# A change to a kernel

A Trainium2 kernel in Tile. Each change is traced through the code before it is run; then its result is given, and at the end why.

## The inputs

From the reference program:

~~~python
D_MODEL = 1024
BATCH = 1
SEQ = 512
DEPTH = 2
PLE_DIM = 256
HEAD_DIM = 64
N_Q_HEADS = 16
N_KV_HEADS = 4
Q_PER_KV = N_Q_HEADS // N_KV_HEADS
WINDOW = 128
BLOCK = 128
ROPE_THETA = 10000.0
ATT_Q = N_Q_HEADS * HEAD_DIM
ATT_KV = N_KV_HEADS * HEAD_DIM
RW_HEADS = 16
RW_HEAD = 64
RW_DIM = RW_HEADS * RW_HEAD
DECAY_RANK = 64
ICLR_RANK = 64
GATE_RANK = 160
RW_SHIFT_COLS = 3 * RW_DIM + DECAY_RANK + ICLR_RANK + GATE_RANK
D_IN = ATT_Q + 2 * ATT_KV + RW_SHIFT_COLS + 2 * D_MODEL
FFN_DIM = 2816
CONV_W = 3
NORM_EPS = 1e-6
GN_EPS = 64e-5
kernel_name = 'hybrid_swa_sink_rwkv7_convffn_ple'
_drawn_inputs = setup_inputs
def setup_inputs(seed: int = 0) -> dict:
    key = jax.random.key(seed)
    ks = iter(jax.random.split(key, 40))
    def nrm(shape, scale):
        return jax.random.normal(next(ks), shape, jnp.float32) * scale
    def gain(n):
        return 1.0 + nrm((DEPTH, n), 0.05)
    L = DEPTH
    return {
        'x': nrm((BATCH, SEQ, D_MODEL), 1.0),
        'p': nrm((DEPTH, BATCH, SEQ, PLE_DIM), 1.0),
        'positions': jnp.broadcast_to(jnp.arange(SEQ, dtype=jnp.int32)[None], (BATCH, SEQ)),
        'norm_mix_pre': gain(D_MODEL),
        'w_in': nrm((L, D_MODEL, D_IN), D_MODEL ** -0.5),
        'att_sinks': nrm((L, N_Q_HEADS), 0.5),
        'w_o_att': nrm((L, ATT_Q, D_MODEL), ATT_Q ** -0.5),
        'rw_mu': jax.random.uniform(next(ks), (L, RW_SHIFT_COLS), jnp.float32),
        'rw_w0': nrm((L, RW_DIM), 0.5),
        'rw_w2': nrm((L, DECAY_RANK, RW_DIM), DECAY_RANK ** -0.5),
        'rw_a0': nrm((L, RW_DIM), 0.5),
        'rw_a2': nrm((L, ICLR_RANK, RW_DIM), ICLR_RANK ** -0.5),
        'rw_g2': nrm((L, GATE_RANK, RW_DIM), GATE_RANK ** -0.5),
        'rw_k_k': 0.85 + nrm((L, RW_DIM), 0.1),
        'rw_k_a': 1.0 + nrm((L, RW_DIM), 0.1),
        'rw_r_k': nrm((L, RW_HEADS, RW_HEAD), 0.1),
        'rw_gn_w': gain(RW_DIM),
        'rw_gn_b': nrm((L, RW_DIM), 0.01),
        'w_o_rw': nrm((L, RW_DIM, D_MODEL), RW_DIM ** -0.5),
        'w_out': nrm((L, D_MODEL, D_MODEL), D_MODEL ** -0.5),
        'norm_mix_post': gain(D_MODEL),
        'norm_ffn_pre': gain(D_MODEL),
        'w_up': nrm((L, D_MODEL, 2 * FFN_DIM), D_MODEL ** -0.5),
        'conv_w': nrm((L, CONV_W, 2 * FFN_DIM), CONV_W ** -0.5),
        'conv_b': nrm((L, 2 * FFN_DIM), 0.01),
        'w_down': nrm((L, FFN_DIM, D_MODEL), FFN_DIM ** -0.5),
        'norm_ffn_post': gain(D_MODEL),
        'w_ple': nrm((L, PLE_DIM, D_MODEL), PLE_DIM ** -0.5),
        'w_ple_gate': nrm((L, D_MODEL, D_MODEL), D_MODEL ** -0.5),
        'norm_ple': gain(D_MODEL),
    }
def setup_inputs(seed=0):
    import zlib
    import numpy as np
    out = dict(_drawn_inputs(seed))
    spreads = {}
    factors = {'att_sinks': 4.558, 'rw_gn_b': 5.219, 'conv_b': 4.903}
    for name, (base, spread) in spreads.items():
        noise = np.random.default_rng([zlib.crc32(name.encode()), seed]).standard_normal(out[name].shape)
        drawn = base * np.exp(spread * noise) if base else spread * noise
        out[name] = __import__('jax').numpy.asarray(drawn.astype(out[name].dtype))
    for name, factor in factors.items():
        out[name] = (out[name] * factor).astype(out[name].dtype)
    return out
~~~

## The kernel

This version passes the check below. Parts that the changes do not touch are left out, as marked.

~~~python
from contextlib import ExitStack
import numpy as np
import concourse.bass as bass
import concourse.tile as tile
from concourse import mybir
from concourse._compat import with_exitstack
from concourse.masks import make_identity
F32 = mybir.dt.float32
F32R = mybir.dt.float32r
I32 = mybir.dt.int32
AF = mybir.ActivationFunctionType
ALU = mybir.AluOpType
AX = mybir.AxisListType
PSUM = bass.MemoryType.PSUM
DRAM = bass.MemoryType.DRAM
P = 128
T = 512
DM = 1024
KT = DM // P
C = 64
NC = T // C
NB = T // P
FF = 2816
FT = FF // P
NORM_EPS = 1e-6
GN_EPS = 64e-5
DECAY = float(np.exp(-0.5))
NEG = -1e30
RSQRT_SEED = 1597463007.0
V_NAMES = [
    ("pre", 8), ("post", 8), ("fpre", 8), ("fpost", 8), ("ple", 8),
    ("mu_r", 8), ("mu_k", 8), ("mu_v", 8), ("mu_wa", 1), ("mu_g", 2),
    ("w0", 8), ("a0", 8), ("k_k", 8), ("k_a", 8), ("r_k", 8), ("gn_w", 8), ("gn_b", 8),
    ("cw0", 44), ("cw1", 44), ("cw2", 44), ("cb", 44), ("sink", 16),
]
V_OFF = {}
# ... lines 37 to 40 left out
NV = _o
class Ctx:
    pass
class Trunk:
    def __init__(self, ctx, tc, a, out, L, dbg):
        self.tc, self.nc, self.a, self.out, self.L, self.dbg = tc, tc.nc, a, out, L, dbg or {}
        nc = self.nc
        self.nx = self.nw = 0
        self.cls = "x"
        self.lo_eng = nc.vector
        self.const = ctx.enter_context(tc.tile_pool(name="const", bufs=1))
        self.wpool = ctx.enter_context(tc.tile_pool(name="wpool", bufs=1))
        self.small = ctx.enter_context(tc.tile_pool(name="small", bufs=4))
        self.sp = ctx.enter_context(tc.tile_pool(name="spool", bufs=1))
        self.psm = ctx.enter_context(tc.tile_pool(name="psm", bufs=1, space=PSUM))
        self.pst = ctx.enter_context(tc.tile_pool(name="pst", bufs=2, space=PSUM))
        self.pss = ctx.enter_context(tc.tile_pool(name="pss", bufs=3, space=PSUM))
        self.dram = ctx.enter_context(tc.tile_pool(name="dram", bufs=1, space=DRAM))
        const = self.const
        self.ident = const.tile([P, P], F32, name="ident")
        make_identity(nc, self.ident)
        self.ones1 = const.tile([P, 1], F32, name="ones1")
        nc.vector.memset(self.ones1, 1.0)
    def constants(self):
        nc, const, ident = self.nc, self.const, self.ident
        self.blockones = const.tile([P, P], F32, name="blockones")
        nc.gpsimd.memset(self.blockones, 0.0)
        nc.gpsimd.memset(self.blockones[0:64, 0:64], 1.0)
        nc.gpsimd.memset(self.blockones[64:128, 64:128], 1.0)
        self.ind2 = const.tile([P, 2], F32, name="ind2")
        nc.gpsimd.memset(self.ind2, 0.0)
        nc.gpsimd.memset(self.ind2[0:64, 0:1], 1.0)
        nc.gpsimd.memset(self.ind2[64:128, 1:2], 1.0)
        self.smask = const.tile([P, T], F32, name="smask")
        nc.gpsimd.memset(self.smask, 1.0)
        nc.gpsimd.memset(self.smask.rearrange("p (c t) -> p c t", t=C)[:, :, 0:1], 0.0)
        self.amask = const.tile([P, P], F32, name="amask")
# ... lines 78 to 83 left out
        self.ST = [const.tile([P, 2, 2, 64], F32, name=f"ST{i}") for i in range(2)]
        for t_ in self.ST:
            nc.gpsimd.memset(t_, 0.0)
    def att_constants(self, ap):
        nc, ident = self.nc, self.ident
        self.perm = ap.tile([P, P], F32, name="perm")
# ... lines 90 to 93 left out
        self.tmask = ap.tile([P, 2 * P], F32, name="tmask")
# ... lines 95 to 97 left out
        nc.gpsimd.affine_select(out=self.tmask, in_=self.tmask, pattern=[[1, 2 * P]], base=-1,
                                channel_multiplier=-1, compare_op=ALU.is_ge, fill=NEG)
    def dump(self, name, ap, idx=None):
        if name in self.dbg:
            self.nc.sync.dma_start(self.dbg[name] if idx is None else self.dbg[name][idx], ap)
    def PM(self, cls="m"):
        if cls == "x":
            self.nx = (self.nx + 1) % 3
            cls = "mmf"[self.nx]
        return self.psm.tile([P, T], F32, name="p" + cls, tag="p" + cls, bufs={"m": 2, "f": 1}[cls])
    def PT(self, name="tp"):
        return self.pst.tile([P, T], F32, name=name, tag="tp")
    def PS(self, name="sc"):
        return self.pss.tile([P, T], F32, name=name, tag="sc")
    def dma(self, out, in_):
        return self.nc.sync.dma_start(out=out, in_=in_)
    def act(self, out, in_, func=AF.Copy, **kw):
        return self.nc.scalar.activation(out=out, in_=in_, func=func, **kw)
    def tt(self, out, in0, in1, op):
        return self.nc.vector.tensor_tensor(out=out, in0=in0, in1=in1, op=op)
    def ts(self, out, in0, s1, s2=None, op0=ALU.mult, op1=ALU.add):
        return self.nc.vector.tensor_scalar(out=out, in0=in0, scalar1=s1, scalar2=s2, op0=op0, **({} if s2 is None else {"op1": op1}))
    def stt(self, out, in0, s, in1, op0, op1):
        return self.nc.vector.scalar_tensor_tensor(out=out, in0=in0, scalar=s, in1=in1, op0=op0, op1=op1)
    def load_w(self, src, kn, width=P, cls="m"):
        if cls == "x":
            self.nw = (self.nw + 1) % 2
            cls = "mf"[self.nw]
        nb = {"m": (2, 3, 3), "f": (1, 2, 2)}[cls]
        w = self.wpool.tile([P, kn, width], F32, name="w", tag="w" + cls, bufs=nb[0])
        self.dma(w, src)
        wh = self.wpool.tile([P, kn, width], F32R, name="wh", tag="wh" + cls, bufs=nb[1])
        self.act(wh, w)
        wl = self.wpool.tile([P, kn, width], F32R, name="wl", tag="wl" + cls, bufs=nb[2])
        self.lo_eng.tensor_tensor(out=wl, in0=w, in1=wh.bitcast(F32), op=ALU.subtract)
        return wh, wl
    def split(self, src, hi, lo):
        self.act(hi, src)
        self.tt(lo, src, hi.bitcast(F32), ALU.subtract)
        return hi, lo
    def mm3(self, ps, lhs, rhs, start, stop):
        (wh, wl), (ah, al) = lhs, rhs
        mm = self.nc.tensor.matmul
        mm(ps, wh, ah, start=start, stop=False)
        mm(ps, wh, al, start=False, stop=False)
        mm(ps, wl, ah, start=False, stop=stop)
    def proj(self, src, act, width=P, cls=None):
        cls = cls or self.cls
        ps = self.PM(cls)
        n, k0 = len(act), 0
        while k0 < n:
            kn = min(4, n - k0)
            wh, wl = self.load_w(src[:, k0:k0 + kn, :], kn, width, cls)
            for k in range(kn):
                self.mm3(ps[:width], (wh[:, k], wl[:, k]), act[k0 + k], k0 + k == 0, k0 + k == n - 1)
            k0 += kn
        return ps
    def rsqrt(self, v, shape, name):
        y = self.small.tile(shape, F32, name=name + "y")
        self.ts(y.bitcast(I32), v.bitcast(I32), -0.5, RSQRT_SEED)
        t = self.small.tile(shape, F32, name=name + "t")
        for _ in range(3):
            self.tt(t, y, y, ALU.mult)
            self.stt(t, t, -0.5, v, ALU.mult, ALU.mult)
            self.stt(y, t, 1.5, y, ALU.add, ALU.mult)
        return y
    def rstd_bcast(self, acc, eps):
        nc = self.nc
        ps = self.PT("ssq")
        for b in range(NB):
            nc.tensor.matmul(ps[:, b:b + 1], acc[:, b * P:(b + 1) * P], self.ones1, start=b == 0, stop=b == NB - 1)
        v = self.small.tile([P, NB], F32, name="nv")
        self.ts(v, ps[:, 0:NB], 1.0 / DM, eps)
        y = self.rsqrt(v, [P, NB], "nr")
        pb = self.PT("rstd")
        for b in range(NB):
            nc.tensor.matmul(pb[:, b * P:(b + 1) * P], y[:, b:b + 1].broadcast_to([P, P]), self.ident, start=True, stop=True)
        return pb
    def sumsq(self, srcs, N):
        acc = N("acc")
        for i, s in enumerate(srcs):
            if i == 0:
                self.act(acc, s, AF.Square)
            else:
                q = N("sq")
                self.act(q, s, AF.Square)
                self.tt(acc, acc, q, ALU.add)
        return acc
    def pre_norm(self, xs, g, N, H):
        rs = self.rstd_bcast(self.sumsq(xs, N), NORM_EPS)
        res = []
        for k in range(KT):
            h = N("hn")
            self.stt(h, xs[k], g[:, k:k + 1], rs, ALU.mult, ALU.mult)
            res.append(self.split(h, H("hh", F32R), H("hl", F32R)))
        return res
    def post_norm(self, ys, g, eps, xs, N):
        rs = self.rstd_bcast(self.sumsq(ys, N), eps)
        for k in range(KT):
            self.stt(ys[k], ys[k], g[:, k:k + 1], rs, ALU.mult, ALU.mult)
            self.tt(xs[k], xs[k], ys[k], ALU.add)
    def dt(self, name, n=DM):
        return self.dram.tile([n, T], F32, name=name)
    @staticmethod
    def row(t, k):
        return t[k * P:(k + 1) * P, :]
    @staticmethod
    def alloc(pool, tag, bufs):
        def f(name, dt=F32):
            return pool.tile([P, T], dt, name=name, tag=tag, bufs=bufs)
        return f
    def load_vec(self, l):
        vec = self.const.tile([P, NV], F32, name="vec", bufs=1)
        self.dma(vec, self.a["vecs"][l])
        def vv(n):
            o, c = V_OFF[n]
            return vec[:, o:o + c]
        self.vv = vv
    def derived(self, n, s1, s2, name):
        t = self.const.tile([P, V_OFF[n][1]], F32, name=name, bufs=1)
        self.ts(t, self.vv(n), s1, s2)
        return t
    def shift(self, ps, n, col, t, parts=P):
        mu = self.vv("mu_" + n)[:parts, col:col + 1]
        self.act(t[:parts], ps[:parts], scale=self.om[n][:parts, col:col + 1])
        self.stt(t[:parts, 1:], ps[:parts, :T - 1], mu, t[:parts, 1:], ALU.mult, ALU.add)
        return t
    def trig(self, N, csd):
        nc = self.nc
        freq = self.const.tile([P, 2], F32, name="freq")
# ... lines 228 to 230 left out
        ang = N("ang")
        nc.vector.tensor_copy(out=ang, in_=posi)
        self.ts(ang, ang, freq[:, 0:1])
        c1 = 6.28125
        c2 = float(np.array(int(np.float32(2 * np.pi - c1).view(np.int32)) & ~0xFFF, np.int32).view(np.float32))
        c3 = float(np.float32(2 * np.pi - c1 - c2))
        for x, (off, add) in enumerate(((0.0, 0.0), (0.25, float(np.pi / 2)))):
            kr, ki, rr = N("kr"), N("ki", I32), N("rr")
            self.ts(kr, ang, float(1 / (2 * np.pi)), off)
            nc.vector.tensor_copy(out=ki, in_=kr)
            nc.vector.tensor_copy(out=kr, in_=ki)
            self.stt(rr, kr, -c1, ang, ALU.mult, ALU.add)
            self.stt(rr, kr, -c2, rr, ALU.mult, ALU.add)
            self.stt(rr, kr, -c3, rr, ALU.mult, ALU.add)
            if add:
                self.ts(rr, rr, add, op0=ALU.add)
            self.ts(rr, rr, 3.1415925, -3.1415925, ALU.min, ALU.max)
            self.act(rr, rr, AF.Sin)
            if x == 0:
                self.ts(rr, rr, freq[:, 1:2])
            self.dma(self.row(csd, x), rr)
    def lora(self, l, N, W):
        a, h = self.a, self.h
        wa = self.shift(self.proj(a["w_wa"][l], h), "wa", 0, N("wa"))
        self.act(wa[0:64], wa[0:64], AF.Tanh)
        self.wa = self.split(wa, W("wah", F32R), W("wal", F32R))
        sg = []
        for i, parts in enumerate((P, 32)):
            t = self.shift(self.proj(a["w_g1" if i == 0 else "w_g2"][l], h, width=parts), "g", i, N("sg"), parts)[:parts]
            self.act(t, t, AF.Tanh, scale=0.5)
            self.ts(t, t, 1.0, 0.5, ALU.add, ALU.mult)
            sg.append(self.split(t, N("sgh", F32R)[:parts], N("sgl", F32R)[:parts]))
        self.gd = self.dt(f"gd{l}")
        for j in range(8):
            gw = self.load_w(a["w_g"][l, j], 2)
            gp = self.PM()
            self.mm3(gp, (gw[0][:, 0], gw[1][:, 0]), sg[0], True, False)
            self.mm3(gp, (gw[0][0:32, 1], gw[1][0:32, 1]), sg[1], False, True)
            g = N("g")
            self.act(g, gp)
            self.dma(self.row(self.gd, j), g)
    def attention(self, l, ap, N, F):
        nc, a, h, small = self.nc, self.a, self.h, self.small
        Q, V, O = self.alloc(ap, "Q", 10), self.alloc(ap, "V", 2), self.alloc(ap, "O", 16)
        cosT, sinT = (self.alloc(ap, "cs", 2)(n) for n in ("cosT", "sinT"))
        self.dma(sinT, self.row(self.csd, 0))
        self.dma(cosT, self.row(self.csd, 1))
        def rope(ps):
            q, t = Q("q"), N("qs")
            self.act(q, ps)
            sw = self.PT("swap")
            nc.tensor.matmul(sw, self.perm, q, start=True, stop=True)
            self.tt(t, sw, sinT, ALU.mult)
            self.tt(q, q, cosT, ALU.mult)
            self.tt(q, q, t, ALU.add)
            return q
        kT = [rope(self.proj(a["w_k_att"][l, j], h)) for j in range(2)]
        vps = [self.PM() for _ in range(2)]
        for kq in range(4):
            wv = self.load_w(a["w_v_att"][l, :, kq * 2:(kq + 1) * 2, :], 2, 256)
            for tt in range(NB):
                o_ = vps[tt // 2][:, (tt % 2) * 256:(tt % 2 + 1) * 256]
                for k2 in range(2):
                    hh, hl = (x[:, tt * P:(tt + 1) * P] for x in h[kq * 2 + k2])
                    first = kq == 0 and k2 == 0 and tt % 2 == 0
                    last = kq == 3 and k2 == 1 and tt % 2 == 1
                    nc.tensor.matmul(o_, hh, wv[0][:, k2], start=first, stop=False)
                    nc.tensor.matmul(o_, hh, wv[1][:, k2], start=False, stop=False)
                    nc.tensor.matmul(o_, hl, wv[0][:, k2], start=False, stop=last)
        vt = [V("vt").rearrange("p (b x) -> p b x", b=2) for _ in range(2)]
        for i in range(2):
            self.act(vt[i], vps[i].rearrange("p (b x) -> p b x", b=2))
        qT = []
        oh, ol = [], []
        sink = self.vv("sink").rearrange("p (g i) -> p g i", g=2)
        for gp in range(2):
            for j in range(4):
                qT.append(rope(self.proj(a["w_q"][l, gp * 4 + j], h)))
                self.dump("qT", qT[-1], gp * 4 + j)
            oh.append([O("oh", F32R) for _ in range(4)])
            ol.append([O("ol", F32R) for _ in range(4)])
            for n in range(NB):
                self.attend(gp, n, qT, kT, vt, oh[gp], ol[gp], sink[:, gp], N)
# ... lines 314 to 325 left out
    def attend(self, gp, n, qT, kT, vt, oh, ol, sink, N):
        nc, small = self.nc, self.small
        kb = [n] if n == 0 else [n - 1, n]
        KW = P * len(kb)
        tm = self.tmask[:, P:] if n == 0 else self.tmask
        mx = small.tile([P, 8], F32, name="mx")
# ... lines 332 to 344 left out
        m_, nm, es, den, rec = (small.tile([P, 8], F32, name=x) for x in ("m_", "nm", "es", "den", "rec"))
# ... lines 346 to 374 left out
    def rwkv(self, l, rp):
        self.od = []
        R = Ctx()
        R.T = self.alloc(rp, "T", 7)
        R.U = self.alloc(rp, "U", 3)
        R.rp = rp
        self.bvd = self.dt(f"bvd{l}")
        R.yact = []
        for grp in range(4):
            self.rwkv_group(l, grp, R)
        return R
    def rwkv_prep(self, l, j, gi, R, X2, DC, ssp, nd):
        nc, a, h, vv, dv, rp = self.nc, self.a, self.h, self.vv, self.dv, R.rp
        NP_ = 32
# ... lines 389 to 391 left out
        def ch(t):
            return t.rearrange("p (c t) -> p c t", t=C)
# ... lines 394 to 398 left out
        self.act(th, xw, AF.Tanh, scale=0.5, bias=dv["w0h"][:, c1])
        xa = self.PM()
        self.mm3(xa, (wa2[0][64:128, 0], wa2[1][64:128, 0]), (self.wa[0][64:128], self.wa[1][64:128]), True, True)
        ta = Tm("tha")
        self.act(ta, xa, AF.Tanh, scale=0.5, bias=dv["a0h"][:, c1])
        self.ts(th, th, 1.0, op0=ALU.add)
        D, Di = Tm("D"), Tm("Di")
        nc.vector.tensor_tensor_scan(Di, self.smask, th, 0.0, op0=ALU.mult, op1=ALU.add)
        self.act(D, Di, AF.Exp, scale=-0.5 * DECAY)
        self.act(Di, Di, AF.Exp, scale=0.5 * DECAY)
        nc.gpsimd.tensor_copy(out=DC[:, gi], in_=ch(D)[:, :, C - 1])
        q.AR = rp.tile([P, NC, 2, C], F32, name="AR", tag="AR", bufs=4)
        av, rv = q.AR[:, :, 0, :], q.AR[:, :, 1, :]
        bk = [rp.tile([P, T], F32, name="bk", tag="bk", bufs=4) for _ in range(2)]
        def bkv(x, hf):
            return bk[hf].rearrange("p (c x t) -> p c x t", x=2, t=C)[:, :, x, :]
        sq = Tm("kksq")
        self.act(sq, k, AF.Square, scale=vv("k_k")[:, c1])
# ... lines 417 to 437 left out
        q.AM = [rp.tile([P, NC, P], F32, name="AM", tag="AM", bufs=8) for _ in range(2)]
        mb = self.amask.rearrange("p (o x) -> p o x", o=1).broadcast_to([P, 4, P])
        for hh in range(2):
            rows = slice(hh * 64, hh * 64 + 64)
            for hf in range(2):
                ap = self.PT("A")
                for c in range(4):
                    nc.tensor.matmul(ap[:, c * P:(c + 1) * P], bk[hf][rows, c * P:(c + 1) * P],
                                     q.AR[rows, hf * 4 + c].rearrange("p x t -> p (x t)"), start=True, stop=True)
                self.tt(q.AM[hh][:, hf * 4:hf * 4 + 4], ap.rearrange("p (c x) -> p c x", c=4), mb, ALU.mult)
            for b in range(2):
                o_ = b * NP_ + gi * 16 + hh * 8
                self.dma(nd[o_:o_ + 8].rearrange("c s t -> s c t"), q.AM[hh][b * 32:b * 32 + 32, :, b * 32:b * 32 + 32])
        q.bkT = []
        for hf in range(2):
            bkc = bk[hf].rearrange("p (c x) -> p c x", x=P)
            nc.gpsimd.tensor_tensor(out=bkc, in0=bkc, op=ALU.mult,
                                    in1=DC[:, gi, hf * 4:hf * 4 + 4].rearrange("p (c o) -> p c o", o=1).broadcast_to([P, 4, P]))
            tp = self.PT("bkT")
            for c in range(4):
                nc.tensor.transpose(tp[:, c * P:(c + 1) * P], bkc[:, c], self.ident)
            t = rp.tile([P, 4, P], F32, name="bkT", tag="bkT", bufs=6)
            self.act(t, tp.rearrange("p (c x) -> p c x", c=4))
            q.bkT.append(t)
        v = self.shift(self.proj(a["w_v"][l, j], h), "v", j, Tm("v"))
        bon = self.PT("bonus")
        nc.tensor.matmul(bon, self.blockones, r, start=True, stop=True)
        vp = self.PT("vT")
        for c in range(4):
            nc.tensor.transpose(vp[:, c * P:(c + 1) * P], v[:, c * P:(c + 1) * P], self.ident)
        for par in range(2):
            self.act(X2[64:128, :, par, gi].rearrange("p c h x -> p c (h x)"),
                     vp[par * 64:par * 64 + 64].rearrange("p (c x) -> p c x", c=4))
        self.tt(v, bon, v, ALU.mult)
        self.dma(self.row(self.bvd, j), v)
        return q
    def rwkv_inverse(self, l, grp, R, pairs, ssp, nd):
        nc, rp, small = self.nc, R.rp, self.small
        G, NP_ = 2, 32
        zd = self.dram.tile([2 * NP_, 32, 32], F32, name=f"zd{l}_{grp}")
        ud = self.dram.tile([NP_, 32, 32], F32, name=f"ud{l}_{grp}")
        Z = [rp.tile([P, 2 * NC, 64], F32, name="Z", tag="Z", bufs=4) for _ in range(G)]
        rin, zt = (z[64:128].rearrange("p c t -> p (c t)").rearrange("p (s t) -> p s t", t=32) for z in Z)
        ssp = ssp[64:128]
        self.dma(rin, nd)
        self.ts(ssp, ssp, 1e-24, op0=ALU.max)
        rs = small.tile([P, 32], F32, name="rs")[64:128]
        nc.vector.reciprocal(out=rs, in_=ssp)
        self.tt(rin, rin, rs.rearrange("p (o t) -> p o t", o=1).broadcast_to([2 * NP_, 32, 32]), ALU.mult)
        nc.gpsimd.memset(zt, 0.0)
        nc.vector.tensor_copy(out=zt.rearrange("p s t -> p (s t)")[:, ::33], in_=rs)
        tmp = rp.tile([P, 256], F32, name="tmp", bufs=1)[64:128]
        for jj in range(31):
# ... lines 491 to 519 left out
    def rwkv_group(self, l, grp, R):
        nc, rp, small, vv = self.nc, R.rp, self.small, self.vv
        G = 2
        X2 = rp.tile([P, 4, 2, G, 2, 64], F32, name="X2", tag="X2", bufs=2)
        ssp = small.tile([P, 32], F32, name="ssp")
        DC = small.tile([P, G, NC], F32, name="DC")
        nd = self.dram.tile([64, 32, 32], F32, name=f"nd{l}_{grp}")
        pairs = [self.rwkv_prep(l, grp * G + gi, gi, R, X2, DC, ssp, nd) for gi in range(G)]
        Z = self.rwkv_inverse(l, grp, R, pairs, ssp, nd)
        st = None
        Y = []
        gh = [(gi, hh) for gi in range(G) for hh in range(2)]
        for c in range(NC):
            cp, par = c // 2, c % 2
            if c % 4 == 0:
                Y.append(rp.tile([P, 2, G, 2, 64], F32, name="Y", tag="Y", bufs=3))
# ... lines 536 to 544 left out
            rsb = rp.tile([64, G * P], F32, name="rsb", bufs=2)
# ... lines 546 to 572 left out
        for hf in range(2):
            yv = Y[hf].rearrange("p c g h x -> p (c g h) x")
            sm, vr = small.tile([P, 8], F32, name="gsum"), small.tile([P, 8], F32, name="gvar")
            nc.vector.tensor_reduce(out=sm, in_=yv, op=ALU.add, axis=AX.X)
            self.ts(sm, sm, 1.0 / 64)
            def b8(t):
                return t.rearrange("p (c o) -> p c o", o=1).broadcast_to([P, 8, 64])
            self.tt(yv, yv, b8(sm), ALU.subtract)
            sq = rp.tile([P, 8, 64], F32, name="gsq", tag="U", bufs=3)
# ... lines 582 to 585 left out
        for gi in range(G):
# ... lines 587 to 589 left out
            for cp in range(4):
                nc.tensor.transpose(yt[:, cp * P:(cp + 1) * P], Y[cp // 2][:, cp % 2, gi].rearrange("p h x -> p (h x)"), self.ident)
            bv, g, o = R.U("bv"), R.U("g"), R.U("yo")
            self.dma(bv, self.row(self.bvd, j))
            self.dma(g, self.row(self.gd, j))
            self.act(o, yt, AF.Identity, scale=vv("gn_w")[:, c1], bias=vv("gn_b")[:, c1])
            self.tt(o, o, bv, ALU.add)
            self.tt(o, o, g, ALU.mult)
            self.dma(self.row(self.yrd, j), o)
    def gate(self, l, name, F, dst):
        for m in range(KT):
            ps = self.proj(self.a[name][l, m], self.h, cls="f")
            t = F("gt")
            self.act(t, ps, AF.Tanh, scale=0.5)
            self.dma(self.row(dst, m), t)
    def run(self):
        nc, tc, a = self.nc, self.tc, self.a
        row = self.row
        H = self.alloc(self.sp, "H", 16)
        WA = self.alloc(self.sp, "WA", 2)
        F = self.alloc(self.sp, "F", 3)
        self.csd = self.dt("csd", 2 * P)
        x_src = [row(a["xT"], k) for k in range(KT)]
        self.load_vec(0)
        xstack = ExitStack()
        xpool = xstack.enter_context(tc.tile_pool(name="x0", bufs=1))
        X, N = self.alloc(xpool, "X", 8), self.alloc(xpool, "N", 8)
        xs = []
        for k in range(KT):
            t = X("x")
            self.dma(t, x_src[k])
            xs.append(t)
        for l in range(self.L):
            if l > 0:
                self.load_vec(l)
                xd = self.dt(f"xd{l}")
                for k in range(KT):
                    self.dma(row(xd, k), xs[k])
                x_src = [row(xd, k) for k in range(KT)]
            vv = self.vv
            h = self.h = self.pre_norm(xs, vv("pre"), N, H)
            for k in range(KT):
                self.dump("h", h[k][0].bitcast(F32), k)
            xstack.close()
            self.om = {n: self.derived("mu_" + n, -1.0, 1.0, "om_" + n) for n in ("r", "k", "v", "wa", "g")}
            self.dv = dict(w0h=self.derived("w0", 0.5, 0.0, "w0h"), a0h=self.derived("a0", 0.5, 0.0, "a0h"),
                           nkk=self.derived("k_k", -1.0, 0.0, "nkk"), hkk=self.derived("k_k", 0.5, 0.0, "hkk"),
                           ka1=self.derived("k_a", 0.5, 0.0, "ka1"), ka2=self.derived("k_a", -0.5, 1.0, "ka2"))
            self.yrd = self.dt(f"yrd{l}")
            self.cls = "m"
            self.lo_eng = nc.gpsimd
            with tc.tile_pool(name=f"att{l}", bufs=1) as ap:
                N = self.alloc(ap, "N", 26)
# ... lines 643 to 650 left out
            rp = rst.enter_context(tc.tile_pool(name=f"rw{l}", bufs=1))
            R = self.rwkv(l, rp)
            self.tbd = self.dt(f"tbd{l}")
            self.gate(l, "w_gb", F, self.tbd)
            yact = []
            tags = ["T"] * 7 + ["bk"] * 4 + ["bkT"] * 5
            bufs = {"T": 7, "bk": 4, "bkT": 6}
            for j in range(8):
                t = F("yr")
                self.dma(t, row(self.yrd, j))
                hi, lo = (rp.tile([P, T], F32R, name="yr", tag=tags[2 * j + x], bufs=bufs[tags[2 * j + x]]) for x in range(2))
                yact.append(self.split(t, hi, lo))
                self.dump("yrw", hi.bitcast(F32), j)
            self.cls = "x"
            self.lo_eng = nc.vector
            mixed = []
            for m in range(KT):
                ps = self.proj(a["w_or"][l, m], yact)
                tb, mt = F("tb"), F("mt")
                self.dma(tb, row(self.tbd, m))
                self.dma(mt, row(self.mad, m))
                self.stt(tb, tb, 1.0, ps, ALU.add, ALU.mult)
                self.tt(tb, tb, mt, ALU.add)
                mixed.append(self.split(tb, H("mh", F32R), H("ml", F32R)))
            rst.close()
            xstack = ExitStack()
            fp = xstack.enter_context(tc.tile_pool(name=f"ff{l}", bufs=1))
            N = self.alloc(fp, "G", 62)
            xs = []
            for k in range(KT):
                t = N("x")
                self.dma(t, x_src[k])
                xs.append(t)
            pa = []
            for k in range(2):
                t = N("p")
                self.dma(t, a["pT"][l, k * P:(k + 1) * P, :])
                pa.append(self.split(t, N("ph", F32R), N("pl", F32R)))
            def lin(name, act):
                ys = []
                for m in range(KT):
                    ps = self.proj(a[name][l, m], act)
                    t = N("yo")
                    self.act(t, ps)
                    ys.append(t)
                return ys
            ed = self.dt(f"ed{l}")
            def e_tiles(ms):
                for m in ms:
                    ps = self.proj(a["w_ple"][l, m], pa)
                    t = F("e")
                    self.act(t, ps)
                    self.dma(row(ed, m), t)
            ys = lin("w_out", mixed)
            e_tiles(range(0, 4))
            self.post_norm(ys, vv("post"), 4 * NORM_EPS, xs, N)
            for k in range(KT):
                self.dump("x1", xs[k], k)
            h = self.pre_norm(xs, vv("fpre"), N, H)
            u = self.ffn(l, h, N)
            ys = lin("w_dn", u)
            e_tiles(range(4, 8))
            self.post_norm(ys, vv("fpost"), NORM_EPS, xs, N)
            for k in range(KT):
                self.dump("x2", xs[k], k)
            xa = [self.split(xs[k], H("xh", F32R), H("xl", F32R)) for k in range(KT)]
            ys = []
            for m in range(KT):
                e, tg = N("e"), N("tg")
                self.dma(e, row(ed, m))
                ps = self.proj(a["w_pg"][l, m], xa)
                self.act(tg, ps, AF.Tanh, scale=0.5)
                self.stt(e, tg, 1.0, e, ALU.add, ALU.mult)
                ys.append(e)
            self.post_norm(ys, vv("ple"), 4 * NORM_EPS, xs, N)
        for k in range(KT):
            self.dma(row(self.out, k), xs[k])
        xstack.close()
    def ffn(self, l, h, N):
        a, vv = self.a, self.vv
        def conv(m):
            ps = self.proj(a["w_up"][l, m], h)
            t = N("cv")
            self.act(t, ps, AF.Identity, scale=vv("cw2")[:, m:m + 1], bias=vv("cb")[:, m:m + 1])
            self.stt(t[:, 1:], ps[:, :T - 1], vv("cw1")[:, m:m + 1], t[:, 1:], ALU.mult, ALU.add)
            self.stt(t[:, 2:], ps[:, :T - 2], vv("cw0")[:, m:m + 1], t[:, 2:], ALU.mult, ALU.add)
            return t
        u = []
        for m in range(FT):
            ua = conv(m)
            ub = conv(FT + m)
            self.act(ua, ua, AF.Gelu_apprx_tanh)
            self.tt(ua, ua, ub, ALU.mult)
            u.append(self.split(ua, N("uh", F32R), N("ul", F32R)))
        return u
@with_exitstack
def trunk(ctx, tc, a, out, L=2, dbg=None):
    Trunk(ctx, tc, a, out, L, dbg).run()
IN_NAMES = ["xT", "pT", "positions", "freq", "vecs", "w_wa", "w_g1", "w_g2", "w_wa2", "w_g", "w_k_att", "w_v_att", "w_q",
            "w_ga", "w_gb", "w_oa", "w_or", "w_k", "w_r", "w_v", "w_out", "w_up", "w_dn", "w_ple", "w_pg"]
def layout(inp):
    i = {k: np.asarray(v) for k, v in inp.items()}
    L = i["w_in"].shape[0]
    def tiles(w, width=P):
        l_, k_, n_ = w.shape
        r = w.reshape(l_, k_ // P, P, n_ // width, width).transpose(0, 3, 2, 1, 4)
        return np.ascontiguousarray(r)
    def cols(v):
        return v.reshape(L, -1, P).transpose(0, 2, 1)
# ... lines 760 to 765 left out
    sg = np.concatenate([-np.ones(half, np.float32), np.ones(half, np.float32)])
    d["freq"] = np.ascontiguousarray(np.stack([np.tile(f, 4), np.tile(sg, 2)], 1))
# ... lines 768 to 773 left out
    d["w_k_att"] = tiles(k)
    d["w_v_att"] = np.ascontiguousarray(v.reshape(L, KT, P, 256).transpose(0, 2, 1, 3))
    d["w_r"], d["w_k"], d["w_v"] = tiles(rr), tiles(rk), tiles(rv)
    d["w_wa"] = tiles(np.concatenate([wd, ad], -1))[:, 0]
    d["w_g1"] = tiles(gd[:, :, :128])[:, 0]
    d["w_g2"] = tiles(gd[:, :, 128:], 32)[:, 0]
# ... lines 780 to 790 left out
    parts = {
        "pre": cols(i["norm_mix_pre"]), "post": cols(i["norm_mix_post"]), "fpre": cols(i["norm_ffn_pre"]),
        "fpost": cols(i["norm_ffn_post"]), "ple": cols(i["norm_ple"]),
        "mu_r": cols(mu[:, :1024]), "mu_k": cols(mu[:, 1024:2048]), "mu_v": cols(mu[:, 2048:3072]),
        "mu_wa": cols(mu[:, 3072:3200]), "mu_g": mg.transpose(0, 2, 1),
        "w0": cols(i["rw_w0"]), "a0": cols(i["rw_a0"]), "k_k": cols(i["rw_k_k"]), "k_a": cols(i["rw_k_a"]),
# ... lines 797 to 803 left out
def kernel(**inputs):
# ... lines 805 to 809 left out
    for name in IN_NAMES:
        arr = np.ascontiguousarray(d[name])
        arrays[f"in_{name}_dram"] = arr
        aps[name] = nc.dram_tensor(f"in_{name}_dram", arr.shape, mybir.dt.from_np(arr.dtype), kind="ExternalInput").ap()
    out = nc.dram_tensor("out_0_dram", (DM, T), F32, kind="ExternalOutput").ap()
# ... lines 815 to 819 left out
~~~

## The check

Each version is built for the chip and then run in the instruction-level simulator with its race detector on. The run must end, and the outputs must be finite and agree with the reference within bounds. A version can fail by a data race, a semaphore race, a deadlock, NaN or inf, wrong values, a read of memory that it has not written, or a refusal by the build. The simulator fills memory that was never written with NaN and refuses most reads of bytes that still belong to an earlier tile. Tile gives a tile its slot at its first write; tiles of one tag take their slots in the order in which the code first writes them, while other ready work may be reordered; a deadlock over slots is found when the kernel is built.

## Change 1, to the kernel above

~~~diff
--- before.py
+++ after.py
@@ -20,6 +20,8 @@
 C = 64
 NC = T // C
 NB = T // P
+TH = T // 2
+HALVES = (slice(0, TH), slice(TH, T))
 FF = 2816
 FT = FF // P
 NORM_EPS = 1e-6
@@ -47,6 +49,7 @@
         nc = self.nc
         self.nx = self.nw = 0
         self.cls = "x"
+        self.pre = {}
         self.lo_eng = nc.vector
         self.const = ctx.enter_context(tc.tile_pool(name="const", bufs=1))
         self.wpool = ctx.enter_context(tc.tile_pool(name="wpool", bufs=1))
@@ -131,6 +134,34 @@
         wl = self.wpool.tile([P, kn, width], F32R, name="wl", tag="wl" + cls, bufs=nb[2])
         self.lo_eng.tensor_tensor(out=wl, in0=w, in1=wh.bitcast(F32), op=ALU.subtract)
         return wh, wl
+    def load_wk(self, src, width, N):
+        res = []
+        n, k0 = src.shape[1], 0
+        cls = "m" if self.cls == "x" else self.cls
+        while k0 < n:
+            kn = min(4, n - k0)
+            w = self.wpool.tile([P, kn, width], F32, name="w", tag="w" + cls, bufs=2)
+            self.dma(w, src[:, k0:k0 + kn, :])
+            wh, wl = (N(x, F32R).rearrange("p (k x) -> p k x", k=4)[:, :kn, :width] for x in ("kwh", "kwl"))
+            self.act(wh, w)
+            self.lo_eng.tensor_tensor(out=wl, in0=w, in1=wh.bitcast(F32), op=ALU.subtract)
+            res += [(wh[:, k], wl[:, k]) for k in range(kn)]
+            k0 += kn
+        return res
+    def proj_half(self, ps, ws, act, hs):
+        n = len(act)
+        for k in range(n):
+            self.mm3(ps[:, hs], ws[k], tuple(x[:, hs] for x in act[k]), k == 0, k == n - 1)
+    def lead(self, jobs, act, N):
+        out = []
+        for i, (key, src, width) in enumerate(jobs):
+            ps = self.PM("m") if i < 2 else self.PM("f") if i == 2 else self.PS("lead")
+            out.append((key, ps, width, self.load_wk(src, width, N)))
+        for hs in HALVES:
+            for key, ps, width, ws in out:
+                self.proj_half(ps[:width], ws, act, hs)
+            yield
+        self.pre = {key: ps for key, ps, _, _ in out}
     def split(self, src, hi, lo):
         self.act(hi, src)
         self.tt(lo, src, hi.bitcast(F32), ALU.subtract)
@@ -141,7 +172,9 @@
         mm(ps, wh, ah, start=start, stop=False)
         mm(ps, wh, al, start=False, stop=False)
         mm(ps, wl, ah, start=False, stop=stop)
-    def proj(self, src, act, width=P, cls=None):
+    def proj(self, src, act, width=P, cls=None, key=None):
+        if key in self.pre:
+            return self.pre.pop(key)
         cls = cls or self.cls
         ps = self.PM(cls)
         n, k0 = len(act), 0
@@ -161,41 +194,40 @@
             self.stt(t, t, -0.5, v, ALU.mult, ALU.mult)
             self.stt(y, t, 1.5, y, ALU.add, ALU.mult)
         return y
-    def rstd_bcast(self, acc, eps):
+    def rstd_half(self, acc, eps, hs):
         nc = self.nc
         ps = self.PT("ssq")
-        for b in range(NB):
-            nc.tensor.matmul(ps[:, b:b + 1], acc[:, b * P:(b + 1) * P], self.ones1, start=b == 0, stop=b == NB - 1)
-        v = self.small.tile([P, NB], F32, name="nv")
-        self.ts(v, ps[:, 0:NB], 1.0 / DM, eps)
-        y = self.rsqrt(v, [P, NB], "nr")
+        for b in range(2):
+            nc.tensor.matmul(ps[:, b:b + 1], acc[:, hs.start + b * P:hs.start + (b + 1) * P], self.ones1, start=b == 0, stop=b == 1)
+        v = self.small.tile([P, 2], F32, name="nv")
+        self.ts(v, ps[:, 0:2], 1.0 / DM, eps)
+        y = self.rsqrt(v, [P, 2], "nr")
         pb = self.PT("rstd")
-        for b in range(NB):
+        for b in range(2):
             nc.tensor.matmul(pb[:, b * P:(b + 1) * P], y[:, b:b + 1].broadcast_to([P, P]), self.ident, start=True, stop=True)
-        return pb
-    def sumsq(self, srcs, N):
+        return pb[:, 0:TH]
+    def addsq(self, acc, src, hs, first, N, eng=None):
+        if first:
+            return self.act(acc[:, hs], src, AF.Square)
+        q = N("sq")
+        self.act(q[:, hs], src, AF.Square)
+        (eng or self.nc.vector).tensor_tensor(out=acc[:, hs], in0=acc[:, hs], in1=q[:, hs], op=ALU.add)
+    def pre_norm(self, xs, g, N, hb, hs):
         acc = N("acc")
-        for i, s in enumerate(srcs):
-            if i == 0:
-                self.act(acc, s, AF.Square)
-            else:
-                q = N("sq")
-                self.act(q, s, AF.Square)
-                self.tt(acc, acc, q, ALU.add)
-        return acc
-    def pre_norm(self, xs, g, N, H):
-        rs = self.rstd_bcast(self.sumsq(xs, N), NORM_EPS)
-        res = []
         for k in range(KT):
-            h = N("hn")
-            self.stt(h, xs[k], g[:, k:k + 1], rs, ALU.mult, ALU.mult)
-            res.append(self.split(h, H("hh", F32R), H("hl", F32R)))
-        return res
-    def post_norm(self, ys, g, eps, xs, N):
-        rs = self.rstd_bcast(self.sumsq(ys, N), eps)
+            self.addsq(acc, xs[k][:, hs], hs, k == 0, N)
+        rs = self.rstd_half(acc, NORM_EPS, hs)
         for k in range(KT):
-            self.stt(ys[k], ys[k], g[:, k:k + 1], rs, ALU.mult, ALU.mult)
-            self.tt(xs[k], xs[k], ys[k], ALU.add)
+            t = N("hn")
+            self.stt(t[:, hs], xs[k][:, hs], g[:, k:k + 1], rs, ALU.mult, ALU.mult)
+            hi, lo = (x[:, hs] for x in hb[k])
+            self.act(hi, t[:, hs])
+            self.nc.gpsimd.tensor_tensor(out=lo, in0=t[:, hs], in1=hi.bitcast(F32), op=ALU.subtract)
+    def post_norm(self, ys, acc, g, eps, xs, hs):
+        rs = self.rstd_half(acc, eps, hs)
+        for k in range(KT):
+            self.stt(ys[k][:, hs], ys[k][:, hs], g[:, k:k + 1], rs, ALU.mult, ALU.mult)
+            self.nc.gpsimd.tensor_tensor(out=xs[k][:, hs], in0=xs[k][:, hs], in1=ys[k][:, hs], op=ALU.add)
     def dt(self, name, n=DM):
         return self.dram.tile([n, T], F32, name=name)
     @staticmethod
@@ -251,12 +283,12 @@
             self.dma(self.row(csd, x), rr)
     def lora(self, l, N, W):
         a, h = self.a, self.h
-        wa = self.shift(self.proj(a["w_wa"][l], h), "wa", 0, N("wa"))
+        wa = self.shift(self.proj(a["w_wa"][l], h, key="wa"), "wa", 0, N("wa"))
         self.act(wa[0:64], wa[0:64], AF.Tanh)
         self.wa = self.split(wa, W("wah", F32R), W("wal", F32R))
         sg = []
         for i, parts in enumerate((P, 32)):
-            t = self.shift(self.proj(a["w_g1" if i == 0 else "w_g2"][l], h, width=parts), "g", i, N("sg"), parts)[:parts]
+            t = self.shift(self.proj(a["w_g1" if i == 0 else "w_g2"][l], h, width=parts, key="g%d" % i), "g", i, N("sg"), parts)[:parts]
             self.act(t, t, AF.Tanh, scale=0.5)
             self.ts(t, t, 1.0, 0.5, ALU.add, ALU.mult)
             sg.append(self.split(t, N("sgh", F32R)[:parts], N("sgl", F32R)[:parts]))
@@ -284,7 +316,7 @@
             self.tt(q, q, cosT, ALU.mult)
             self.tt(q, q, t, ALU.add)
             return q
-        kT = [rope(self.proj(a["w_k_att"][l, j], h)) for j in range(2)]
+        kT = [rope(self.proj(a["w_k_att"][l, j], h, key="k%d" % j)) for j in range(2)]
         vps = [self.PM() for _ in range(2)]
         for kq in range(4):
             wv = self.load_w(a["w_v_att"][l, :, kq * 2:(kq + 1) * 2, :], 2, 256)
@@ -461,7 +493,7 @@
             q.bkT.append(t)
         v = self.shift(self.proj(a["w_v"][l, j], h), "v", j, Tm("v"))
         bon = self.PT("bonus")
-        nc.tensor.matmul(bon, self.blockones, r, start=True, stop=True)
+        self.last_prep = nc.tensor.matmul(bon, self.blockones, r, start=True, stop=True).ins
         vp = self.PT("vT")
         for c in range(4):
             nc.tensor.transpose(vp[:, c * P:(c + 1) * P], v[:, c * P:(c + 1) * P], self.ident)
@@ -613,24 +645,34 @@
         self.load_vec(0)
         xstack = ExitStack()
         xpool = xstack.enter_context(tc.tile_pool(name="x0", bufs=1))
-        X, N = self.alloc(xpool, "X", 8), self.alloc(xpool, "N", 8)
-        xs = []
-        for k in range(KT):
-            t = X("x")
-            self.dma(t, x_src[k])
-            xs.append(t)
+        X, N = self.alloc(xpool, "X", 8), self.alloc(xpool, "N", 36)
+        xs = [X("x") for _ in range(KT)]
+        for hs in HALVES:
+            for k in range(KT):
+                self.dma(xs[k][:, hs], x_src[k][:, hs])
+        tail = lambda hs: None
         for l in range(self.L):
+            vv = self.vv
             if l > 0:
                 self.load_vec(l)
+            hb = self.h = h = [(H("hh", F32R), H("hl", F32R)) for _ in range(KT)]
+            jobs = [("wa", a["w_wa"][l], P), ("g0", a["w_g1"][l], P), ("g1", a["w_g2"][l], 32)]
+            jobs += [("k%d" % j, a["w_k_att"][l, j], P) for j in range(2)]
+            ld = self.lead(jobs, h, N)
+            for hs in HALVES:
+                tail(hs)
+                self.pre_norm(xs, self.vv("pre"), N, hb, hs)
+                next(ld)
+            next(ld, None)
+            if l > 0:
                 xd = self.dt(f"xd{l}")
                 for k in range(KT):
                     self.dma(row(xd, k), xs[k])
                 x_src = [row(xd, k) for k in range(KT)]
-            vv = self.vv
-            h = self.h = self.pre_norm(xs, vv("pre"), N, H)
             for k in range(KT):
                 self.dump("h", h[k][0].bitcast(F32), k)
             xstack.close()
+            vv = self.vv
             self.om = {n: self.derived("mu_" + n, -1.0, 1.0, "om_" + n) for n in ("r", "k", "v", "wa", "g")}
             self.dv = dict(w0h=self.derived("w0", 0.5, 0.0, "w0h"), a0h=self.derived("a0", 0.5, 0.0, "a0h"),
                            nkk=self.derived("k_k", -1.0, 0.0, "nkk"), hkk=self.derived("k_k", 0.5, 0.0, "hkk"),
@@ -686,14 +728,24 @@
                 t = N("p")
                 self.dma(t, a["pT"][l, k * P:(k + 1) * P, :])
                 pa.append(self.split(t, N("ph", F32R), N("pl", F32R)))
-            def lin(name, act):
-                ys = []
-                for m in range(KT):
-                    ps = self.proj(a[name][l, m], act)
-                    t = N("yo")
-                    self.act(t, ps)
-                    ys.append(t)
-                return ys
+            def lin(src, act, nk, evac):
+                acc = N("acc")
+                ys = [N("yo") for _ in range(KT)]
+                def done(m, ps, hs):
+                    sq = evac(ys[m][:, hs], ps[:, hs], m, hs)
+                    self.addsq(acc, sq, hs, m == 0, N)
+                for m in range(KT - nk):
+                    done(m, self.proj(src(m), act), slice(0, T))
+                ws = [self.load_wk(src(m), P, N) for m in range(KT - nk, KT)]
+                for hs in HALVES:
+                    for m in range(KT - nk, KT):
+                        ps = self.PM("x")
+                        self.proj_half(ps, ws[m - KT + nk], act, hs)
+                        done(m, ps, hs)
+                return ys, acc
+            def copy(y, ps, m, hs):
+                self.act(y, ps)
+                return ps
             ed = self.dt(f"ed{l}")
             def e_tiles(ms):
                 for m in ms:
@@ -701,35 +753,49 @@
                     t = F("e")
                     self.act(t, ps)
                     self.dma(row(ed, m), t)
-            ys = lin("w_out", mixed)
-            e_tiles(range(0, 4))
-            self.post_norm(ys, vv("post"), 4 * NORM_EPS, xs, N)
+            ys, acc = lin(lambda m: a["w_out"][l, m], mixed, 4, copy)
+            hb = h = [(H("hh", F32R), H("hl", F32R)) for _ in range(KT)]
+            ld = self.lead([(m, a["w_up"][l, m], P) for i in range(3) for m in (i, FT + i)], h, N)
+            for i, hs in enumerate(HALVES):
+                self.post_norm(ys, acc, vv("post"), 4 * NORM_EPS, xs, hs)
+                self.pre_norm(xs, vv("fpre"), N, hb, hs)
+                if i == 0:
+                    e_tiles(range(0, 4))
+                next(ld)
+            next(ld, None)
             for k in range(KT):
                 self.dump("x1", xs[k], k)
-            h = self.pre_norm(xs, vv("fpre"), N, H)
             u = self.ffn(l, h, N)
-            ys = lin("w_dn", u)
+            ys, acc = lin(lambda m: a["w_dn"][l, m], u, 0, copy)
             e_tiles(range(4, 8))
-            self.post_norm(ys, vv("fpost"), NORM_EPS, xs, N)
+            xa = [(H("xh", F32R), H("xl", F32R)) for _ in range(KT)]
+            for hs in HALVES:
+                self.post_norm(ys, acc, vv("fpost"), NORM_EPS, xs, hs)
+                for k in range(KT):
+                    hi, lo = (x[:, hs] for x in xa[k])
+                    self.act(hi, xs[k][:, hs])
+                    self.tt(lo, xs[k][:, hs], hi.bitcast(F32), ALU.subtract)
             for k in range(KT):
                 self.dump("x2", xs[k], k)
-            xa = [self.split(xs[k], H("xh", F32R), H("xl", F32R)) for k in range(KT)]
-            ys = []
-            for m in range(KT):
-                e, tg = N("e"), N("tg")
-                self.dma(e, row(ed, m))
-                ps = self.proj(a["w_pg"][l, m], xa)
-                self.act(tg, ps, AF.Tanh, scale=0.5)
-                self.stt(e, tg, 1.0, e, ALU.add, ALU.mult)
-                ys.append(e)
-            self.post_norm(ys, vv("ple"), 4 * NORM_EPS, xs, N)
-        for k in range(KT):
-            self.dma(row(self.out, k), xs[k])
+            def ple(y, ps, m, hs):
+                tg = N("tg")
+                self.dma(y, row(ed, m)[:, hs])
+                self.act(tg[:, hs], ps, AF.Tanh, scale=0.5)
+                self.stt(y, tg[:, hs], 1.0, y, ALU.add, ALU.mult)
+                return y
+            ys, acc = lin(lambda m: a["w_pg"][l, m], xa, 4, ple)
+            gp = vv("ple")
+            def tail(hs, ys=ys, acc=acc, gp=gp, xs=xs):
+                self.post_norm(ys, acc, gp, 4 * NORM_EPS, xs, hs)
+        for hs in HALVES:
+            tail(hs)
+            for k in range(KT):
+                self.dma(row(self.out, k)[:, hs], xs[k][:, hs])
         xstack.close()
     def ffn(self, l, h, N):
         a, vv = self.a, self.vv
         def conv(m):
-            ps = self.proj(a["w_up"][l, m], h)
+            ps = self.proj(a["w_up"][l, m], h, key=m)
             t = N("cv")
             self.act(t, ps, AF.Identity, scale=vv("cw2")[:, m:m + 1], bias=vv("cb")[:, m:m + 1])
             self.stt(t[:, 1:], ps[:, :T - 1], vv("cw1")[:, m:m + 1], t[:, 1:], ALU.mult, ALU.add)
~~~

### Trace

1. The diff, in order.
 - `TH`, `HALVES`: column slices 0:256 and 256:512. `self.pre = {}`: finished PSUM tiles by key.
 - `load_wk`: stage `w` in tag "w"+cls, kept `kwh`/`kwl` in the caller's tag through `N`. `proj_half`: one half-bank group. `lead`: PSUM from "pm" (2), "pf" (1), "sc" (up to 3).
 - `proj`: takes `key` and may return a tile from `self.pre`.
 - `rstd_half`, `addsq`, `pre_norm`, `post_norm`: half width, tag "tp", `small` tags, plus `acc`, `sq`, `hn` through `N`; some adds and subtractions move to GpSimd on SBUF operands.
 - `lora`, `attention`: keys "wa", "g0", "g1", "k0", "k1". `rwkv_prep`: stores `.ins` only.
 - `run`: "N" of pool x0 goes from 8 to 36; `load_vec(l)` comes before `tail`; `lin` is rewritten with `acc`/`sq` in tag "G" (62); `xa` and ple are halved; the output is stored by halves. `ffn`: key m.

2. The `lead` generator. `next` 1 creates tiles, loads weights and runs half 0; `next` 2 runs half 1; `next(ld, None)` sets `self.pre`. The ffn keys are 0, 22, 1, 23, 2, 24, and `ffn` calls `conv(0)`, `conv(22)`, `conv(1)`, and so on, so each is popped. Banks: m, m, f, sc, sc, sc. `e_tiles(range(0, 4))` runs between half 0's norm and the first `next`, so its `PM("x")` tiles come before the led ones in the code. That order closes a slot question there.

3. Does the second half's start flag hurt half 0? `proj_half` runs k = 0..7 with `k == 0` starting. The Trainium skill's PSUM page states that first_mm clears written bits over the whole 2 KiB bank but leaves the data. Half 0's group has already ended at k = 7 when half 1 starts (TensorE matmuls complete in program order), so columns 0:256 keep their sums. Each job has its own bank. In `lin` each half takes a new `PM("x")`. Closed.

4. Operands. GpSimd gets `t`, `hi`, `lo`, `xs`, `ys`, all SBUF; `addsq` reads `ps` only on ScalarE. `kwh` views are 4 × 128 = 512 columns, reshaped and then cut to `:width`; for g1, width 32 fits. `acc` columns are written per half through `hs`, and `rstd_half` reads `hs.start + b*P`, 128 columns, b = 0, 1: exactly the written half. `lin`'s full projections use `slice(0, T)`, and halves fill both parts. No unwritten read appears.

5. `vec` has `bufs=1`. At l = 1, `load_vec(1)` writes the new vec before `tail` reads the old one through `gp`. Can that lock? The new DMA waits for tail half 1's `stt`. `pre_norm` half 0 waits for the new vec and holds one "tp" tile (`rstd`). Tail half 1 then needs `ssq` and `rstd` in turn from the remaining "tp" slot; `ssq` is freed after the `ts`, so it can finish. It takes no `N` tile. No cycle shows here.

6. Early lead at l = 0: 5 jobs × 2 chunks × 2 = 20 kept tiles in "N", plus `acc`, `sq`, `hn`; 36 suffice. Banks wa, g0 (pm), g1 (pf), k0, k1 (sc) stay held until `lora` and `attention` pop them. The call order is left out, so whether `vps = [self.PM() for _ in range(2)]` finds free pm slots is not settled by print; no verdict rests on it.

7. Tag "G" during the ffn. Live: `xs` 8 (added to in the later `post_norm`), `pa` hi/lo 2 × 2 = 4 (read by `e_tiles(range(4, 8))`), and `u` growing to 22 × 2 = 44. Total 56, plus cv tiles `ua`, `ub`, at most a few while `u` grows. The lead's 24 weight tiles end after the second `next`, and the w_out `ys` and `acc` end with the `post_norm` of half 1. At the end of `ffn`, 56 of 62 are held and 6 are free.

8. The old `lin("w_dn", u)` also wanted 8 `yo`: 56 + 8 = 64, above 62. How did it pass? `yo` 0..5 fill the 6 slots; m = 6 and m = 7 can stay in PSUM, since `PM("x")` cycles over "mmf", three banks. After m = 7's matmuls all 44 `u` tiles are free, and yo6, yo7 proceed. The passing kernel therefore uses the three banks as overflow for the last outputs.

9. The new `lin(lambda m: a["w_dn"][l, m], u, 0, copy)`: nk = 0, so m runs 0..7 through `done(m, self.proj(src(m), act), slice(0, T))`. First writes in "G": `self.act(y, ps)` takes yo0; `addsq` with first takes `acc`; then yo1, sq1, yo2, sq2, and so on. `acc` lives until `post_norm`; each `sq` is freed by its add. Permanent counts over 56:
 - m = 0: yo0, acc → 58.
 - m = 1: yo1 → 59, sq1 → 60, back to 59.
 - m = 2: yo2 → 60, sq2 → 61, back to 60.
 - m = 3: yo3 → 61, sq3 → 62, back to 61.
 - m = 4: yo4 → 62. sq4 would be number 63.

10. What can free a slot for sq4? `xs` and `yo`/`acc` wait for `post_norm`, after this `lin`. `pa` waits for `e_tiles`, whose `PM("x")` tiles follow m = 7 in the same PSUM tags. `u` waits for m = 7's matmuls, because every m reads all 22 entries. So sq4 needs m = 7 to have run.

11. Can m = 7 run? `copy` returns `ps`, so sq4 is `self.act(q[:, hs], src, AF.Square)` on PSUM ps4, and ps4 stays held until sq4 is written. yo5 and yo6 come after sq4 in tag "G", so ps5 and ps6 also stay held. Three consecutive `PM("x")` tiles are two "pm" and one "pf", all the banks `PM` has. ps7 has ps4's class: if it is "pf", its only slot is ps4; if "pm", both slots are among ps4..ps6. It cannot be written. The led tiles use explicit classes and do not advance `nx`; all were popped and consumed in `ffn`.

12. The cycle: sq4 waits for a `u` slot; `u` waits for m = 7's matmuls; these wait for a bank; the bank waits for sq4 (directly or behind it). Could `load_w` or reordering break it? Its tiles are in `wpool`, and reordering does not change the first-write order within a tag. Nothing does.

13. Remaining places: w_out's `lin` peaks at 8 + 4 + 9 + 16 kept weights plus `sq`, under 62. w_pg has `u` freed, so space is ample. The output stores read each half after its `tail`.

14. Weighing: the slot cycle in layer 0's w_dn holds on every schedule, and it would be found while the kernel is built, ahead of any value. The vec order and the led banks in attention are lesser questions. The forecast is a deadlock over slots of tag "G" and the three `PM` banks.

Verdict before the run: it deadlocks (chance of passing: 5 in 100).

### Result

The version deadlocked.

~~~text
DeadlockException: Deadlock detected!
Tile vec_11475 (needed by I-11476, InstDMACopy from kernel.py::116) is waiting for a slot of tag 'vec' (without tag= or offset=, a tile's tag is its name) of pool 'const' (bufs=1); all of that tag's slots are held by vec_86.
Tile sq_10480 (needed by I-10481, InstActivation from kernel.py::118) is waiting for a slot of tag 'G' of pool 'ff0' (bufs=62); all of that tag's slots are held by acc_9941, ph_7097, ph_7103, pl_7098, pl_7104, uh_8237, uh_8251, uh_8265, uh_8353, uh_8441, uh_8529, uh_8617, uh_8705, uh_8793, uh_8881, uh_8969, uh_9057, uh_9145, uh_9233, uh_9321, uh_9409, uh_9497, uh_9585, uh_9673, uh_9761, uh_9849, uh_9937, ul_8238, ul_8252, ul_8266, ul_8354, ul_8442, ul_8530, ul_8618, ul_8706, ul_8794, ul_8882, ul_8970, ul_9058, ul_9146, ul_9234, ul_9322, ul_9410, ul_9498, ul_9586, ul_9674, ul_9762, ul_9850, ul_ [cut]
Tile pm_10697 (needed by I-10704, InstMatmult from kernel.py::172) is waiting for a slot of tag 'pm' (without tag= or offset=, a tile's tag is its name) of pool 'psm' (bufs=2); all of that tag's slots are held by pm_10376, pm_10590.
Tile wh_10823 (needed by I-10824, InstActivation from kernel.py::118) is waiting for a slot of tag 'whm' of pool 'wpool' (bufs=3); all of that tag's slots are held by wh_10718, wh_10754, wh_10790.
Tile w_10805 (needed by I-10806, InstDMACopy from kernel.py::116) is waiting for a slot of tag 'wf' of pool 'wpool' (bufs=1); all of that tag's slots are held by w_10770.
Tile w_11016 (needed by I-11017, InstDMACopy from kernel.py::116) is waiting for a slot of tag 'wm' of pool 'wpool' (bufs=2); all of that tag's slots are held by w_10821, w_10853.
Tile wh_10772 (needed by I-10773, InstActivation from kernel.py::118) is waiting for a slot of tag 'whf' of pool 'wpool' (bufs=2); all of that tag's slots are held by wh_10700, wh_10736.
If the tiles on a line above must be live at the same time, raise bufs= for their tag or give some of them another tag.
[cut]
~~~

## Trying a fix

Steps 9 to 12 found this fault: sq_10480 is sq4 in tag 'G' (bufs=62), and pm_10697 is the later bank wait. The holder list is cut, but its printed names match. The squares of `lin` need slots that do not wait on `u`.

~~~diff
--- before.py
+++ after.py
@@ -734,5 +734,5 @@
                 def done(m, ps, hs):
                     sq = evac(ys[m][:, hs], ps[:, hs], m, hs)
-                    self.addsq(acc, sq, hs, m == 0, N)
+                    self.addsq(acc, sq, hs, m == 0, F)
                 for m in range(KT - nk):
                     done(m, self.proj(src(m), act), slice(0, T))
~~~

Tag F has 3 slots, each freed by its add. In 'G', 56 tiles, `acc` and yo0 to yo4 make 62. sq4 releases ps4, so ps5 to ps7 fit the three banks, m = 7 runs and frees `u`. No bytes are added. The margin is zero, and the vec line may hide a separate cycle, though step 5 argues that the tail can finish. Likely a pass. Chance of passing: 82 in 100.

The patched version passed the check.

The run confirms that moving the squares to tag "F" cures the fault. The patch moves them in all three `lin` calls, since they share `done`, although the traced cycle is in the `w_dn` call alone. The patched version was not run on a chip. It also shows that the `vec` line hid no second cycle, as `load_vec` is unchanged. It does not show any room to spare in "G". Given up: squares held at once in `lin` are limited to the 3 slots of "F", shared with the `e` tiles.

## Why change 1 failed

The rule, from the message: a tile waits until a slot of its tag is released, and a slot is released only after the last use of the tile in it. A temporary that reads a PSUM tile therefore also keeps that bank while it waits for its own slot.

Before the change no `sq` was written inside this loop. `sumsq` came after `lin`, so the last two of the 8 `yo` could sit in PSUM until `u` was freed.

On a chip. The build stops while the instructions are being ordered, so no program exists and nothing reaches a chip.

The trace in hindsight. The forecast of a deadlock was right. Steps 9 to 12 decided it, and they hold. The result settles that the led banks did not stop layer 0 before `w_dn`, which step 6 left open over left-out lines. The pass of the patched version settles more: it keeps the early `load_vec` and the led banks, so the order of step 5 locks nothing, and step 6's order is free of a slot cycle in both layers. The `vec` line of the message was a wait behind the cycle in "G".

To carry over. When a reduction's temporaries are moved into a projection loop, count the tag's slots trip by trip with every long-lived input still held, and check whether the temporary's writer also keeps the PSUM bank that the last projection needs.
